# A change to a kernel

A Trainium2 kernel in Tile for eight cores. Each change is traced through the code before it is run; then its result is given, and at the end why.

## The inputs

From the reference program:

~~~python
D_MODEL = 2048
BATCH = 1
SEQ = 256
DEPTH = 2
N_MIXERS = 2
N_HEADS = 16
HEAD_DIM = D_MODEL // N_HEADS
DSA_KV_HEADS = 4
DSA_GROUP = N_HEADS // DSA_KV_HEADS
IDX_HEADS = 16
IDX_DIM = 128
TOPK_MAX = 256
Q_BLOCK = 128
D_FF = 5632
CONV_WIDTH = 3
ROPE_THETA = 10000.0
NORM_EPS = 1e-6
N_A_LAYERS = (DEPTH + 1) // 2
N_B_LAYERS = DEPTH // 2
DSA_Q_COLS = N_HEADS * HEAD_DIM
DSA_KV_COLS = DSA_KV_HEADS * HEAD_DIM
DSA_QI_COLS = IDX_HEADS * IDX_DIM
DSA_KI_COLS = IDX_DIM
DSA_WI_COLS = IDX_HEADS
DSA_IN_COLS = DSA_Q_COLS + 2 * DSA_KV_COLS + DSA_QI_COLS + DSA_KI_COLS + DSA_WI_COLS
kernel_name = "hybrid_stickbreaking_dsa_convffn"
_drawn_inputs = setup_float32
def setup_float32(seed: int = 0) -> dict:
    key = jax.random.key(0)
    ks = jax.random.split(key, 16)
    f32 = jnp.float32
    def nrm(k, shape, fan_in):
        return jax.random.normal(k, shape, f32) * (fan_in ** -0.5)
    def gain(k, shape):
        return 1.0 + 0.02 * jax.random.normal(k, shape, f32)
    return {
        "x": jax.random.normal(ks[0], (BATCH, SEQ, D_MODEL), f32),
        "attn_norm_g": gain(ks[1], (DEPTH, D_MODEL)),
        "ffn_norm_g": gain(ks[2], (DEPTH, D_MODEL)),
        "sb_w_qkv": nrm(ks[3], (N_A_LAYERS, D_MODEL, 3 * N_HEADS * HEAD_DIM), D_MODEL),
        "sb_w_o": nrm(ks[4], (N_A_LAYERS, N_HEADS * HEAD_DIM, D_MODEL), N_HEADS * HEAD_DIM),
        "dsa_w_in": nrm(ks[5], (N_B_LAYERS, D_MODEL, DSA_IN_COLS), D_MODEL),
        "dsa_q_norm_g": gain(ks[6], (N_B_LAYERS, HEAD_DIM)),
        "dsa_k_norm_g": gain(ks[7], (N_B_LAYERS, HEAD_DIM)),
        "dsa_ik_norm_g": gain(ks[8], (N_B_LAYERS, IDX_DIM)),
        "dsa_w_o": nrm(ks[9], (N_B_LAYERS, N_HEADS * HEAD_DIM, D_MODEL), N_HEADS * HEAD_DIM),
        "ffn_w_up": nrm(ks[10], (DEPTH, D_MODEL, 2 * D_FF), D_MODEL),
        "ffn_conv_w": nrm(ks[11], (DEPTH, CONV_WIDTH, 2 * D_FF), CONV_WIDTH),
        "ffn_conv_b": 0.01 * jax.random.normal(ks[12], (DEPTH, 2 * D_FF), f32),
        "ffn_w_down": nrm(ks[13], (DEPTH, D_FF, D_MODEL), D_FF),
    }
def setup_float32(seed=0):
    import zlib
    import numpy as np
    out = dict(_drawn_inputs(seed))
    spreads = {}
    factors = {'dsa_q_norm_g': 8.0, 'dsa_k_norm_g': 8.0, 'dsa_ik_norm_g': 3.512, 'ffn_conv_b': 3.808}
    for name, (base, spread) in spreads.items():
        noise = np.random.default_rng([zlib.crc32(name.encode()), seed]).standard_normal(out[name].shape)
        drawn = base * np.exp(spread * noise) if base else spread * noise
        out[name] = __import__('jax').numpy.asarray(drawn.astype(out[name].dtype))
    for name, factor in factors.items():
        out[name] = (out[name] * factor).astype(out[name].dtype)
    return out
def setup_inputs():
    return {k: jnp.asarray(v).astype(jnp.bfloat16) for k, v in setup_float32(0).items()}
~~~

## The kernel

This version passes the check below. Parts that the changes do not touch are left out, as marked.

~~~python
import math
import numpy as np
import concourse.bass as bass
from concourse import mybir
F32 = mybir.dt.float32
BF = mybir.dt.bfloat16
FP = mybir.dt.float16
ALU = mybir.AluOpType
ACT = mybir.ActivationFunctionType
AX = mybir.AxisListType
G = [list(range(8))]
AGB = 4
K1 = 5
EPS = 1e-6
NEG = -1.0e30
SC = 1.0 / math.sqrt(128.0)
def input_shard_spec():
    eight = ("core_a", "core_b", "hbm")
    return {
        "sb_w_o": (None, None, eight),
        "dsa_w_o": (None, None, eight),
        "ffn_w_down": (None, None, eight),
    }
def _consts():
# ... lines 25 to 33 left out
    c, s = np.cos(ang), np.sin(ang)
    cos = np.concatenate([c, c], 0)
    sin = np.concatenate([-s, s], 0)
    return np.concatenate([ident, ones, low, strict, nstrict, causal, cos, sin], 1).astype(np.float32)
def kernel(tc, ins, outs):
    nc = tc.nc
    out = outs[0]
    pid = nc.sync.partition_id()
    cst_d = nc.inline_tensor(_consts(), name="cst_tab")
    own_d = nc.inline_tensor(np.eye(8, dtype=np.float32), name="own_tab")
    idb_d = nc.inline_tensor(np.eye(128, dtype=np.float32).astype(mybir.dt.np(BF)), name="idb_tab")
    from contextlib import ExitStack
    es = ExitStack()
    with es:
        wp = es.enter_context(tc.sbuf_pool(name="wp", bufs=1))
        cp = es.enter_context(tc.sbuf_pool(name="cp", bufs=1))
        ap_ = es.enter_context(tc.sbuf_pool(name="ap", bufs=1))
        pp = es.enter_context(tc.psum_pool(name="pp", bufs=1))
        es.enter_context(tc.manual_schedule())
        def bank(name):
            return pp.tile([128, 512], F32, name=name, tag="mm", bufs=5)
        def small(name, dt=F32):
            return pp.tile([128, 2048 // mybir.dt.size(dt)], dt, name=name, tag="sm", bufs=3)
        nc.scalar.preload_act_table_set("natural_log_exp_and_others")
        x_d = ins["x"][0]
        xt = [ap_.tile([128, 2048], BF, name=f"xt{t}", tag="four", bufs=2) for t in range(2)]
        gst = cp.tile([25, 128], BF, name="gst")
        cst = cp.tile([128, 8 * 128 + 256], F32, name="cst")
        idb = cp.tile([128, 128], BF, name="idb")
        wqkv_d = ins["sb_w_qkv"][0]
        wbig = wp.tile([128, 16, 768], BF, name="wqkv", tag="win", bufs=1)
        def lqkv(j, eng):
            eng.dma_start(
                out=wbig[:, :, j * 256 : (j + 1) * 256],
                in_=wqkv_d[:, bass.ds(pid * 256 + j * 2048, 256)].rearrange("(k p) c -> p k c", p=128),
            )
        nc.scalar.dma_start(out=gst[0:16, :], in_=ins["attn_norm_g"][0].rearrange("(r p) -> r p", p=128))
        nc.scalar.dma_start(out=idb[:], in_=idb_d[:, :])
        nc.scalar.dma_start(out=cst[:, 0:256], in_=cst_d[:, 0:256])
        nc.sync.dma_start(out=xt[0][:], in_=x_d[0:128, :])
        lqkv(0, nc.sync)
        nc.sync.dma_start(out=xt[1][:], in_=x_d[128:256, :])
        lqkv(1, nc.sync)
        nc.sync.dma_start(out=cst[:, 256:1280], in_=cst_d[:, 256:1280])
        lqkv(2, nc.sync)
        xo_t = ap_.tile([128, 2, 256], BF, name="xo_t", tag="k1", bufs=K1)
        nc.sync.dma_start(out=xo_t[:], in_=x_d[:, bass.ds(pid * 256, 256)].rearrange("(b p) f -> p b f", p=128))
        def load_wo(name, eng):
            w = wp.tile([128, 16, 256], BF, name=name, tag="wo", bufs=1)
            eng.dma_start(out=w[:], in_=ins[name][0].rearrange("(k p) c -> p k c", p=128))
            return w
        wo0 = load_wo("sb_w_o", nc.sync)
        for n, r0 in (("attn_norm_g", 16), ("ffn_norm_g", 18)):
            l = 1 if n == "attn_norm_g" else 0
            nc.sync.dma_start(out=gst[r0 : r0 + 2, :], in_=ins[n][l, bass.ds(pid * 256, 256)].rearrange("(r p) -> r p", p=128))
        nc.sync.dma_start(out=gst[20:22, :], in_=ins["ffn_norm_g"][1, bass.ds(pid * 256, 256)].rearrange("(r p) -> r p", p=128))
        for r, n in ((22, "dsa_q_norm_g"), (23, "dsa_k_norm_g"), (24, "dsa_ik_norm_g")):
            nc.sync.dma_start(out=gst[r : r + 1, :], in_=ins[n][0:1, :])
        cstg = ap_.tile([11, 8, 128], BF, name="cstg", tag="t2", bufs=4)
        cw, cb = ins["ffn_conv_w"], ins["ffn_conv_b"]
        for half in range(2):
            off = pid * 704 + half * 5632
            nc.sync.dma_start(
                out=cstg[half * 5 : half * 5 + 5, 0:6, :],
                in_=cw[:, :, bass.ds(off, 640)].rearrange("l j (i p) -> i (l j) p", p=128),
            )
            nc.sync.dma_start(
                out=cstg[half * 5 : half * 5 + 5, 6:8, :],
                in_=cb[:, bass.ds(off, 640)].rearrange("l (i p) -> i l p", p=128),
            )
            nc.sync.dma_start(
                out=cstg[10:11, 0:6, half * 64 : half * 64 + 64],
                in_=cw[:, :, bass.ds(off + 640, 64)].rearrange("l j (i p) -> i (l j) p", p=64),
            )
            nc.sync.dma_start(
                out=cstg[10:11, 6:8, half * 64 : half * 64 + 64],
                in_=cb[:, bass.ds(off + 640, 64)].rearrange("l (i p) -> i l p", p=64),
            )
        pida = nc.scalar.partition_id()
        def load_up(l):
            w = wp.tile([128, 16, 1408], BF, name=f"up{l}", tag="up", bufs=1)
# ... lines 115 to 120 left out
            def chunk(c, half):
                if half == 0:
                    part(c * 352, 0, c * 352, 352)
                elif c == 0:
                    part(768, 1, 0, 352)
                else:
                    part(1120, 1, 352, 288)
                    part(704, 1, 640, 64)
            return w, [lambda c=c, h=h: chunk(c, h) for c in range(2) for h in range(2)]
        def load_down(l):
            d = ins["ffn_w_down"][l].rearrange("(r q) c -> r q c", q=704)
            w = wp.tile([128, 8, 5, 256], BF, name=f"dn{l}", tag="dn", bufs=1)
            m = wp.tile([128, 8, 256], BF, name=f"dnm{l}", tag="dnm", bufs=1)
            def chunk(c):
                if c < 4:
                    for r in (2 * c, 2 * c + 1):
                        nc.scalar.dma_start(out=w[:, r], in_=d[r, 0:640, :].rearrange("(i p) c -> p i c", p=128))
                else:
                    for u in range(2):
                        nc.scalar.dma_start(out=m[u * 64 : u * 64 + 64], in_=d[:, 640:704, :].rearrange("r p c -> p r c"))
            return (w, m), [lambda c=c: chunk(c) for c in range(5)]
        ident = cst[:, 0:128]
        ones = cst[:, 128:256]
# ... lines 144 to 149 left out
        epst = cp.tile([128, 1], F32, name="epst")
        nc.gpsimd.memset(epst[:], EPS)
        mine = cp.tile([128, 8], F32, name="mine")
        nc.sync.dma_start(out=mine[:], in_=own_d[bass.ds(pid, 1), :].to_broadcast([128, 8]))
        lneps = cp.tile([128, 1], F32, name="lneps")
        nc.gpsimd.memset(lneps[:], math.log(EPS))
        idh = cp.tile([128, 128], FP, name="idh")
        nc.vector.tensor_copy(idh[:], ident)
        gp = cp.tile([128, 25], F32, name="gp")
        tps = small("gtp", BF)
        nc.tensor.transpose(tps[:, 0:16], gst[0:16, :], idb[0:16, 0:16])
        nc.vector.tensor_copy(gp[:, 0:16], tps[:, 0:16])
        def at(shape, dt, name, tag, bufs):
            return ap_.tile(shape, dt, name=name, tag=tag, bufs=bufs)
        def exchange(dst, src, prep, tb, ns=4200):
            with tc.collective(replica_groups=G, shared_outs=[dst], sems=1, stream=tb) as cc:
                (recv,) = cc.sems
                prep()
                inc = cc.remote_dma_broadcast_einops(dst, src, remote_sem=recv, repeat="R p f -> S p R f")
                cc.wait_inc(recv, inc, acquire=[dst], expected_ns=ns)
        def mms(ps, pairs, start=True, stop=True):
            n = len(pairs)
            for i, (l, r) in enumerate(pairs):
                nc.tensor.matmul(ps, l, r, start=start and i == 0, stop=stop and i == n - 1)
        def split(dst_hi, dst_lo, src):
            nc.scalar.copy(dst_hi, src)
            nc.vector.tensor_tensor(dst_lo, src, dst_hi, ALU.subtract)
        def bcast_rstd(rs, name):
            dg = at([128, 128], F32, f"dg_{name}", "dg", 2)
            nc.vector.tensor_scalar(dg[:], ident, rs, None, ALU.mult)
            ps = small(f"bcp_{name}")
            nc.tensor.matmul(ps[:, 0:128], ones, dg[:], start=True, stop=True)
            bc = at([128, 128], F32, f"bc_{name}", "bc", 3)
            nc.vector.tensor_copy(bc[:], ps[:, 0:128])
            return bc
        def rstd_col(ss, name):
            rs = at([128, 1], F32, f"rs_{name}", "rs", 4)
            nc.scalar.activation(rs[:], ss, ACT.Ln, bias=epst[:], scale=1.0 / 2048.0)
            nc.scalar.activation(rs[:], rs[:], ACT.Exp, scale=-0.5)
            return rs
        def go(g, n=1):
            for _ in range(n):
                next(g)
        def fin(g):
            for _ in g:
                pass
# ... lines 196 to 199 left out
        def enter_t(tb, q):
            ps = small(f"xtp{tb}{q}", BF)
            xps[tb, q] = ps
            for i in range(4):
                k = q * 4 + i
                nc.tensor.transpose(ps[:, i * 128 : (i + 1) * 128], xt[tb][:, k * 128 : (k + 1) * 128], idb[:])
        def enter_e(tb, q):
# ... lines 207 to 212 left out
            for i in range(4):
# ... lines 214 to 216 left out
                )
        def enter_s(tb):
            ss = at([128, 1], F32, f"ss0_{tb}", "ss", 2)
            junk = at([128, 2048], BF, f"junk{tb}", "ag", AGB)
            nc.scalar.activation(junk[:], xt[tb][:], ACT.Square, accum_out=ss[:])
            rc0[tb] = rstd_col(ss[:], f"l0{tb}")
        def enter_bc(tb):
            bc0[tb] = bcast_rstd(rc0[tb][:], f"l0{tb}")
        gsw = cp.tile([128, 3], F32, name="gsw")
        tabc = cp.tile([128, 2, 2, 2, 128], FP, name="tabc")
        tabi = cp.tile([128, 2, 2, 128], F32, name="tabi")
        cvp = cp.tile([128, 8, 12], F32, name="cvp")
# ... lines 229 to 262 left out
        def qk0(tb, w):
            h = h0[tb]
            ps = bank(f"qk{w}ps{tb}")
            for j in range(2):
                c0 = w * 256 + j * 128
                mms(ps[:, j * 128 : (j + 1) * 128], [(wbig[:, k, c0 : c0 + 128], h[:, pr, k, :]) for pr, k in rhs0])
            if bc0[tb] is None:
                enter_bc(tb)
            q32 = at([128, 2, 128], F32, f"q32_{tb}{w}", "k1", K1)
            ps3 = ps[:, 0:256].rearrange("p (a b) -> p a b", a=2)
            nc.vector.scalar_tensor_tensor(q32[:], ps3, SC if w == 0 else 1.0, bc3(bc0[tb][:], 2), ALU.mult, ALU.mult)
            t = at([128, 2, 2, 128], FP, f"qk{tb}{w}", "qk", 4)
            split(t[:, 0], t[:, 1], q32[:])
            qk[tb][w] = t
# ... lines 277 to 284 left out
        O = [None, None]
        def attn0(tb):
            nst = tb + 1
            W = nst * 128
            def t2(name):
                return at([128, 2, 256], F32, f"{name}{tb}", "t2", 4)
            zp = bank(f"z{tb}")
            z = zp[:, 0 : 2 * W].rearrange("p (h s) -> p h s", h=2)
            for hh in range(2):
                for st in range(nst):
                    mms(
                        z[:, hh, st * 128 : st * 128 + 128],
                        [(qk[st][1][:, a, hh, :], qk[tb][0][:, b, hh, :]) for a, b in P3],
                    )
            az = t2("az")
            e = az
            dsl = slice(tb * 128, tb * 128 + 128)
            nc.scalar.activation(az[:, :, 0:W], z, ACT.Abs)
            nc.scalar.activation(e[:, :, 0:W], az[:, :, 0:W], ACT.Exp, scale=-1.0)
            nc.scalar.activation(e[:, :, 0:W], e[:, :, 0:W], ACT.Ln, bias=1.0)
            sp = t2("sp")
            nc.vector.scalar_tensor_tensor(sp[:, :, 0:W], z, 0.0, e[:, :, 0:W], ALU.max, ALU.add)
            nc.vector.tensor_tensor(sp[:, :, dsl], sp[:, :, dsl], bc3(strict, 2), ALU.mult)
            la = t2("la")
            nc.scalar.copy(la[:, :, 0:W], z)
            nc.vector.tensor_tensor(la[:, :, dsl], la[:, :, dsl], bc3(nstrict, 2), ALU.add)
            yield
            ctp = bank(f"ct{tb}")
            ct = ctp[:, 0 : 2 * W].rearrange("p (h s) -> p h s", h=2)
            for st in range(nst):
                prs = [(low, sp[:, :, st * 128 : st * 128 + 128])]
                if st < tb:
                    prs.append((ones, sp[:, :, dsl]))
                mms(ct[:, :, st * 128 : st * 128 + 128], prs)
            a = at([128, 2, 2, 256], FP, f"a{tb}", "t2", 4)
            for hh in range(2):
                nc.vector.tensor_tensor(la[:, hh, 0:W], la[:, hh, 0:W], ct[:, hh, :], ALU.subtract)
                nc.scalar.activation(la[:, hh, 0:W], la[:, hh, 0:W], ACT.Exp)
                nc.scalar.copy(a[:, 0, hh, 0:W], la[:, hh, 0:W])
            for hh in range(2):
                nc.vector.tensor_tensor(a[:, 1, hh, 0:W], la[:, hh, 0:W], a[:, 0, hh, 0:W], ALU.subtract)
            yield
            op = bank(f"o{tb}")
            for hh in range(2):
                mms(
                    op[:, hh * 128 : hh * 128 + 128],
                    [
                        (vv[st][:, x_, hh * 128 : hh * 128 + 128], a[:, y_, hh, st * 128 : st * 128 + 128])
                        for st in range(nst)
                        for x_, y_ in P3
                    ],
                )
            pay = at([128, 512], FP, f"opay{tb}", "k1", K1)
            ev = at([128, 8, 512], FP, f"oev{tb}", "ag", AGB)
            exchange(ev[:], pay[:], lambda: split(pay[:, 0:256], pay[:, 256:512], op[:, 0:256]), tb)
            O[tb] = lambda k, pr: ev[:, k // 2, pr * 256 + (k % 2) * 128 : pr * 256 + (k % 2) * 128 + 128]
            yield
        def wo(tb, w, npr, name):
            ps = [bank(f"wo_{name}{f}") for f in range(2)]
            for f in range(2):
                mms(
                    ps[f][:, 0:128],
                    [(w[:, k, f * 128 : f * 128 + 128], O[tb](k, pr)) for k in range(16) for pr in range(npr)],
                )
            return [p[:, 0:128] for p in ps]
        def send_x(parts, gcol, tb, name, pair, mid=None):
            xn = xown[tb]
            nf = 512 if pair else 256
            pay = at([128, nf // 2 + 1], F32, f"xpay_{name}", "xpay", 2)
            p16 = pay[:].bitcast(FP)
            ev = at([128, 8, nf // 2 + 1], F32, f"xev_{name}", "ag" if pair else "four", AGB if pair else 2)
            sq = at([128, 2, 128], F32, f"sq_{name}", "k1", K1)
            def prep():
                for f in range(2):
                    nc.vector.tensor_tensor(xn[:, f, :], parts[f], xown[tb][:, f, :], ALU.add)
                    nc.scalar.activation(sq[:, f, :], xn[:, f, :], ACT.Square)
                for f in range(2):
                    hi = p16[:, f * 128 : f * 128 + 128]
                    g = gp[:, gcol + f : gcol + f + 1]
                    nc.scalar.activation(hi, xn[:, f, :], ACT.Copy, scale=g)
                    if pair:
                        nc.vector.scalar_tensor_tensor(p16[:, 256 + f * 128 : 384 + f * 128], xn[:, f, :], g, hi, ALU.mult, ALU.subtract)
                if mid is not None:
                    mid()
                ps = small(f"ssp_{name}")
                mms(ps[:, 0:1], [(sq[:, f, :], ones[:, 0:1]) for f in range(2)])
                nc.vector.tensor_copy(pay[:, nf // 2 : nf // 2 + 1], ps[:, 0:1])
            exchange(ev[:], pay[:], prep, tb)
            e16 = ev[:].rearrange("p r f -> p (r f)").bitcast(FP)
            st_ = nf + 2
            def acc(k, pr):
                o = (k // 2) * st_ + pr * 256 + (k % 2) * 128
                return e16[:, o : o + 128]
            R = {"acc": acc}
            def recv():
                ss = at([128, 1], F32, f"ss_{name}", "ss", 2)
                nc.vector.tensor_reduce(ss[:], ev[:, :, nf // 2], AX.X, ALU.add)
                R["rs"] = rstd_col(ss[:], name)
            def recv_bc():
                R["bc"] = bcast_rstd(R["rs"][:], name)
            R["recv"], R["recv_bc"] = recv, recv_bc
            return R
        halos = [cp.tile([128, 11, 2], F32, name="halo0")]
        halo1 = cp.tile([128, 11, 2], FP, name="halo1")
        HB = {0: 0, 1: 1, 5: 2, 6: 3, 2: 4, 3: 5, 7: 6, 8: 7, 10: 8, 4: 9, 9: 10}
        ncb = cp.tile([128, 11], F32, name="ncb")
        PIECES = [((0, 1), (5, 2), (3, 4)), ((0, 1), (2, 3), (5, 4))]
        def ffn_up(l, tb, R, ws, npr, res):
# ... lines 393 to 402 left out
            def slot(i):
                if i == 5 or i == 2:
                    return 1, int(i == 2)
                return (0 if i < 2 else 2), (i in (1, 4)) * npr
# ... lines 407 to 411 left out
            def at_unit(q, fn):
                later.setdefault(q, []).append(fn)
            def stage1(q, last):
# ... lines 415 to 427 left out
                else:
                    nc.scalar.activation(c[:], ut[:, 2:130], ACT.Identity, bias=bias, scale=w(2))
                cv[j] = c
                at_unit(q + 1, lambda: stage2(q, j, ut, c, w))
            def stage2(q, j, ut, c, w):
                nc.vector.scalar_tensor_tensor(c[:], ut[:, 1:129], w(1), c[:], ALU.mult, ALU.add)
                nc.vector.scalar_tensor_tensor(c[:], ut[:, 0:128], w(0), c[:], ALU.mult, ALU.add)
                if j < 5:
                    gate(j, c[:], 128)
                elif j < 10:
                    glu(q, j - 5, cv[j][:], 128)
                else:
                    gate(5, c[0:64, :], 64)
                    vs = at([64, 128], F32, f"vs{l}{tb}", "lo", 1)
                    nc.scalar.copy(vs[:], c[64:128, :])
                    at_unit(q + 2, lambda: glu(q + 1, 5, vs[:], 64))
            def gate(i, g, np_):
                s = at([128, 128], F32, f"s{l}{tb}{i}", "sl", 3)
                se = s[0:np_, :]
                nc.scalar.activation(se, g, ACT.Exp, scale=-1.0)
                nc.scalar.activation(se, se, ACT.Ln, bias=1.0)
                nc.scalar.activation(se, se, ACT.Exp, scale=-1.0)
                sg[i] = (s, g)
            def glu(q, i, v, np_):
                s, g = sg.pop(i)
                se = s[0:np_, :]
                p, s0 = piece(i)
                nc.vector.tensor_tensor(se, se, g, ALU.mult)
                if npr == 1 and np_ == 128:
                    nc.vector.tensor_tensor(p[:, s0, :], se, v, ALU.mult)
                else:
                    nc.vector.tensor_tensor(se, se, v, ALU.mult)
                    nc.scalar.copy(p[0:np_, s0, :], se)
                    at_unit(q + 2, lambda: low_part(i, s, p, s0, np_))
                if i in (1, 2):
                    at_unit(q + 2, lambda: gather(i - 1, lambda: None))
            def low_part(i, s, p, s0, np_):
                if np_ == 128:
                    nc.vector.tensor_tensor(p[:, s0 + 1, :], s[:], p[:, s0, :], ALU.subtract)
                else:
                    nc.vector.tensor_tensor(s[0:64, :], s[0:64, :], p[0:64, s0, :], ALU.subtract)
                    nc.scalar.copy(p[64:128, s0, :], s[0:64, :])
            def gather(pi, prep):
                n = 2 * npr if pi != 1 else npr + 1
                t = piece(PIECES[l][pi][0])[0]
                ev = at([128, 8, n, 128], FP, f"pv{l}{tb}{pi}", "ag", AGB)
                exchange(ev[:].rearrange("p r s t -> p r (s t)"), t[:, 0:n, :].rearrange("p s t -> p (s t)"), prep, tb)
                res.append((ev, n))
            def vec(q):
                if q == 0:
# ... lines 478 to 485 left out
            for q, j in enumerate(order):
                pso = bank(f"up{l}{tb}{q}")[:, 0:128]
                psb[j] = pso
                mms(pso, [(lhs(k, j), acc(k, pr)) for k in range(16) for pr in range(npr)])
                if q < 10:
                    vec(q)
                    yield
            def prep():
                vec(10)
                for q in range(11, 15):
                    for fn in later.pop(q, []):
                        fn()
            gather(2, prep)
            yield
        dgw = cp.tile([128, 11, 3, 128], FP, name="dgw")
        def diag(j):
            for x in range(3):
                nc.scalar.activation(dgw[:, j, x, :], ident, ACT.Copy, scale=cvp[:, 3 + x, j : j + 1])
        class Up1:
# ... lines 505 to 507 left out
            def slot(self, i):
                pi = 0 if i < 2 else (1 if i < 4 else 2)
                if pi not in self.src:
                    self.src[pi] = at([128, 2, 128], FP, f"pd{self.tb}{pi}", "pc", 2)
                return self.src[pi], ({5: 0, 4: 1}[i] if pi == 2 else i % 2)
            def mm(self, G):
                acc, ws = self.R["acc"], self.ws
                ps = bank(f"up1{self.tb}{G[0]}")
                for n, j in enumerate(G):
                    o = 640 if j == 10 else (j // 5) * 768 + (j % 5) * 128
                    mms(ps[:, n * 128 : n * 128 + 128], [(ws[:, k, o : o + 128], acc(k, 0)) for k in range(16)])
                return ps
            def ev(self, G, ps):
                n, tb = len(G), self.tb
                ut = at([128, 4, 130], FP, f"ug{tb}{G[0]}", "ug", 4)
                bc = bc3(self.R["bc"][:], n)
                nc.vector.tensor_tensor(
                    ut[:, 0:n, 2:130], ps[:, 0 : n * 128].rearrange("p (a b) -> p a b", a=n), bc, ALU.mult
                )
                st = HB[G[1]] - HB[G[0]] if n > 1 else 1
                h = halo1[:, HB[G[0]] : HB[G[0]] + (n - 1) * st + 1 : st, :]
                if tb == 0:
                    nc.vector.memset(ut[:, 0:n, 0:2], 0.0)
                    nc.vector.tensor_copy(h, ut[:, 0:n, 128:130])
                else:
                    nc.vector.tensor_copy(ut[:, 0:n, 0:2], h)
                return ut
            def cv(self, G, ut):
                c = small(f"cv1{self.tb}{G[0]}")
                for n, j in enumerate(G):
                    mms(c[:, n * 128 : n * 128 + 128], [(dgw[:, j, x, :], ut[:, n, x : x + 128]) for x in range(3)])
                return c
            def gate(self, G, c, sg):
                ng = sum(1 for j in G if j < 5 or j == 10)
                if ng == 0:
                    return
                s = at([128, 2, 128], F32, f"sg{self.tb}{G[0]}", "t2", 4)
                m = 64 if G[0] == 10 and ng == 1 else 128
                for n in range(ng):
                    j = G[n]
                    mj = 64 if j == 10 else 128
                    nc.scalar.activation(s[0:mj, n, :], c[0:mj, n * 128 : n * 128 + 128], ACT.Exp, bias=ncb[0:mj, j : j + 1], scale=-1.0)
                    if mj == 64 and ng > 1:
                        nc.scalar.copy(s[64:128, n, :], ident[64:128, :])
                nc.scalar.activation(s[0:m, 0:ng, :], s[0:m, 0:ng, :], ACT.Ln, bias=1.0)
                nc.scalar.activation(s[0:m, 0:ng, :], s[0:m, 0:ng, :], ACT.Exp, scale=-1.0)
                for n in range(ng):
                    j = G[n]
                    mj = 64 if j == 10 else 128
                    nc.vector.scalar_tensor_tensor(
                        s[0:mj, n, :], c[0:mj, n * 128 : n * 128 + 128], cvp[0:mj, 7, j : j + 1], s[0:mj, n, :], ALU.add, ALU.mult
                    )
                    sg[5 if j == 10 else j] = s[0:mj, n, :]
                    if j == 10:
                        vs = at([64, 128], F32, f"vs1{self.tb}", "lo", 1)
                        nc.scalar.activation(vs[:], c[64:128, n * 128 : n * 128 + 128], ACT.Identity, bias=cvp[64:128, 7, 10:11])
                        p, s0 = self.slot(5)
                        nc.vector.tensor_tensor(s[0:64, n, :], s[0:64, n, :], vs[:], ALU.mult)
                        nc.scalar.copy(p[0:64, s0, :], s[0:64, n, :])
                        nc.vector.tensor_tensor(s[0:64, n, :], s[0:64, n, :], p[0:64, s0, :], ALU.subtract)
                        nc.scalar.copy(p[64:128, s0, :], s[0:64, n, :])
            def val(self, G, c, sg):
                for n, j in enumerate(G):
                    if 5 <= j < 10:
                        p, s0 = self.slot(j - 5)
                        nc.vector.scalar_tensor_tensor(
                            p[:, s0, :], c[:, n * 128 : n * 128 + 128], cvp[:, 7, j : j + 1], sg.pop(j - 5), ALU.add, ALU.mult
                        )
            def gather(self, pi, prep):
                ev = at([128, 8, 2, 128], FP, f"pv1{self.tb}{pi}", "ag", AGB)
                t = self.src[pi]
                exchange(ev[:].rearrange("p r s t -> p r (s t)"), t[:].rearrange("p s t -> p (s t)"), prep, self.tb, 3000)
                self.res.append((ev, 2))
        def up1_packed(U):
            groups = [[0, 1, 5, 6], [2, 3, 7, 8], [10, 4, 9]]
            ps = []
            for G in groups:
                ps.append(U.mm(G))
                yield
            U.R["recv"]()
            U.R["recv_bc"]()
            for pi, G in enumerate(groups):
                ut = U.ev(G, ps[pi])
                c = U.cv(G, ut)
                U.slot(PIECES[1][pi][0])
                def prep():
                    sg = {}
                    U.gate(G, c, sg)
                    U.val(G, c, sg)
                U.gather(pi, prep)
                yield
        def up1_stream(U):
            groups = [[0, 5], [1, 6], [2, 7], [3, 8], [10], [4], [9]]
            send = {1: 0, 3: 1}
            sg = {}
            prev = None
            def rest(G, ps):
                ut = U.ev(G, ps)
                c = U.cv(G, ut)
                U.gate(G, c, sg)
                U.val(G, c, sg)
            for n, G in enumerate(groups):
                ps = U.mm(G)
                if n == 0:
                    U.R["recv"]()
                    U.R["recv_bc"]()
                if prev is not None:
                    rest(*prev)
                    if n - 1 in send:
                        U.gather(send[n - 1], lambda: None)
                prev = (G, ps)
                if n < len(groups) - 1:
                    yield
            U.gather(2, lambda: rest(*prev))
            yield
        def wslots(l, pi, r, npr):
            w, m = DN[l]
            out_ = []
            sl = 0
            for i in PIECES[l][pi]:
                if i == 5:
                    out_.append((sl, m[:, r, :]))
                    sl += 1
                else:
                    for pr in range(npr):
                        out_.append((sl, w[:, r, i, :]))
                        sl += 1
            return out_
        def down0(tb, res, parts):
            ps = [bank(f"dn{tb}{f}") for f in range(2)]
            for pi in range(3):
                ev, n = res[pi]
                for f in range(2):
                    mms(
                        ps[f][:, 0:128],
                        [
                            (w[:, f * 128 : f * 128 + 128], ev[:, r, s, :])
                            for r in range(8)
                            for s, w in wslots(0, pi, r, 2)
                        ],
                        start=pi == 0,
                        stop=pi == 2,
                    )
                    if pi == 2:
                        parts.append(ps[f][:, 0:128])
                yield
        qi, ki, wic = [None, None], [None, None], [None, None]
        q1, k1, v1 = [[None, None], [None, None]], [None, None], [None, None]
        def swap_rope(ps, tb, slot, name):
# ... lines 657 to 659 left out
            t1 = at([128, 128], F32, f"t1_{name}", "r5", 4)
            if slot is None:
                ct_, st_ = cosT[:, tb * 128 : tb * 128 + 128], sinT[:, tb * 128 : tb * 128 + 128]
            else:
                ct_, st_ = tabi[:, tb, 0, :], tabi[:, tb, 1, :]
            nc.vector.tensor_tensor(t1[:], ps, ct_, ALU.mult)
            nc.vector.tensor_tensor(sw[:], sw[:], st_, ALU.mult)
            nc.vector.tensor_tensor(t1[:], t1[:], sw[:], ALU.add)
            return t1
        def head_sq(ps, name):
            sq = at([128, 128], F32, f"hsq_{name}", "r5", 4)
            nc.scalar.activation(sq[:], ps, ACT.Square)
            return sq
        def head_rms(sq, n, R, r):
            sp_ = small("hss")
            nc.tensor.matmul(sp_[:, 0 : n * 128], ones, sq, start=True, stop=True)
            e2 = R["e2"][:] if n == 1 else bc3(R["e2"][:], n)
            sp3 = sp_[:, 0 : n * 128]
            if n > 1:
# ... lines 679 to 681 left out
            nc.scalar.activation(r, r, ACT.Exp, scale=-0.5)
            return r
        kp2 = [(k, pr) for k in range(16) for pr in range(2)]
        def idx(tb, R, pay_out):
            acc = R["acc"]
            nst = tb + 1
            W = nst * 128
            psw = small(f"wi{tb}")
            mms(psw[:, 0:16], [(acc(k, pr), win[:, k, 384:400]) for k, pr in kp2])
            wc = at([128, 2], F32, f"wic{tb}", "wi", 2)
            wm = at([128, 2, 8], F32, f"wim{tb}", "wim", 2)
            nc.vector.tensor_tensor(wm[:], psw[:, 0:16].rearrange("p (r h) -> p h r", h=2), mine[:].unsqueeze(1).to_broadcast([128, 2, 8]), ALU.mult)
            nc.vector.tensor_reduce(wc[:], wm[:], AX.X, ALU.add)
            ps = bank(f"ip{tb}")
            pk = ps[:, 0:128]
            mms(pk, [(win[:, k, 256:384], acc(k, pr)) for k, pr in kp2])
            R["recv"]()
            R["recv_bc"]()
            e2 = at([128, 128], F32, f"e2_{tb}", "b2", 2)
            nc.scalar.activation(e2[:], R["bc"][:], ACT.Ln)
            nc.scalar.activation(e2[:], e2[:], ACT.Exp, bias=lneps[:], scale=-2.0)
            R["e2"] = e2
            sq = head_sq(pk, f"i{tb}")
            rr = swap_rope(pk, tb, 2, f"i{tb}")
            yield
            t = at([128, 2, 2, 128], FP, f"qi{tb}", "qk", 4)
            kt = at([128, 2, 128], FP, f"ki{tb}", "ki", 2)
            ki[tb] = kt
            r = at([128, 2, 256], F32, f"rl{tb}", "t2", 4)
            for hh in range(2):
                p = bank(f"iq{tb}{hh}")[:, 0:128]
                mms(p, [(win[:, k, hh * 128 : hh * 128 + 128], acc(k, pr)) for k, pr in kp2])
                if hh == 0:
                    hr = head_rms(sq[:], 1, R, at([128, 128], F32, f"hr_i{tb}", "r5", 4)[:])
                    nc.vector.tensor_tensor(rr[:], rr[:], hr, ALU.mult)
                    split(kt[:, 0, :], kt[:, 1, :], rr[:])
                    yield
                rq = swap_rope(p, tb, None, f"q{tb}{hh}")
                split(t[:, 0, hh, :], t[:, 1, hh, :], rq[:])
            yield
            def score(hh):
                lg = bank(f"lg{tb}{hh}")
                for st in range(nst):
                    o = st * 128
                    mms(lg[:, o : o + 128], [(t[:, a, hh, :], ki[st][:, b, :]) for a, b in P3])
                return lg
            pay = at([128, 256], F32, f"scp{tb}", "k1", K1)
            ev = at([128, 8, W], F32, f"sev{tb}", "ag", AGB)
            def prep():
                for hh in range(2):
                    lg = score(hh)
                    nc.scalar.activation(r[:, hh, 0:W], lg[:, 0:W], ACT.Relu)
                nc.vector.tensor_scalar(pay[:, 0:W], r[:, 0, 0:W], wc[:, 0:1], None, ALU.mult)
                nc.vector.scalar_tensor_tensor(pay[:, 0:W], r[:, 1, 0:W], wc[:, 1:2], pay[:, 0:W], ALU.mult, ALU.add)
            exchange(ev[:], pay[:, 0:W], prep, tb)
            pay_out.append(ev)
            yield
        SB = [None, None]
        def topk(tb, ev):
            W = (tb + 1) * 128
            sc = at([128, 256], F32, f"sc{tb}", "k1", K1)
            s_ = sc[:, 0:W]
            nc.vector.tensor_reduce(s_, ev[:].rearrange("p r f -> p f r"), AX.X, ALU.add)
            dsl = slice(tb * 128, tb * 128 + 128)
            nc.vector.tensor_tensor(sc[:, dsl], sc[:, dsl], causal, ALU.add)
            yield
            wk = at([128, 256], F32, f"wk{tb}", "k1", K1)
            m8 = at([128, 8], F32, f"m8_{tb}", "m8", 2)
            cur = sc
            for it in range(8):
                nc.vector.max(m8[:], cur[:, 0:W])
                if it < 7:
                    nc.vector.match_replace(wk[:, 0:W], m8[:], cur[:, 0:W], -3.0e38)
                    cur = wk
                yield
            th = at([128, 1], F32, f"th{tb}", "th", 2)
            nc.vector.tensor_scalar(th[:], m8[:, 7:8], -1.0e29, None, ALU.max)
            sb = at([128, 256], F32, f"sb{tb}", "v0", 2)
            nc.vector.tensor_scalar(sb[:, 0:W], s_, th[:], NEG, ALU.is_lt, ALU.mult)
            SB[tb] = sb
            yield
        def vproj1(tb, R):
            ps = bank(f"v1p{tb}")
            mms(ps[:, 0:128], [(R["acc"](k, 0), win[:, k, 400:528]) for k in range(16)])
            v = at([128, 128], FP, f"v1_{tb}", "v1", 2)
            nc.scalar.activation(v[:], ps[:, 0:128], ACT.Copy, scale=R["rs"][:])
            v1[tb] = v
        def qkproj1(tb, R):
            ps = bank(f"qp{tb}")
            for n, c0 in enumerate((528, 656, 784)):
                mms(ps[:, n * 128 : n * 128 + 128], [(win[:, k, c0 : c0 + 128], R["acc"](k, 0)) for k in range(16)])
                yield
            p3 = ps[:, 0:384].rearrange("p (a b) -> p a b", a=3)
            t3 = lambda nm: at([128, 3, 128], F32, f"{nm}_q{tb}", "t2", 4)
            sq, sw, t1 = t3("sq"), t3("sw"), t3("t1")
            nc.scalar.activation(sq[:], p3, ACT.Square)
            nc.scalar.copy(sw[0:64], p3[64:128])
            nc.scalar.copy(sw[64:128], p3[0:64])
            for cs, (dst, src) in enumerate(((t1, p3), (sw, sw[:]))):
                nc.vector.tensor_tensor(dst[:, 0:2, :], src[:, 0:2, :], bc3(tabc[:, tb, 0, cs, :], 2), ALU.mult)
                nc.vector.tensor_tensor(dst[:, 2, :], src[:, 2, :], tabc[:, tb, 1, cs, :], ALU.mult)
            yield
            hr = t3("hr")
            head_rms(sq[:].rearrange("p a b -> p (a b)"), 3, R, hr[:])
            nc.vector.tensor_tensor(t1[:], t1[:], sw[:], ALU.add)
            t = at([128, 3, 128], FP, f"qk1_{tb}", "q1", 2)
            nc.vector.tensor_tensor(t[:], t1[:], hr[:], ALU.mult)
            q1[tb] = [t[:, 0, :], t[:, 1, :]]
            k1[tb] = t[:, 2, :]
            yield
        def attn1(tb):
            nst = tb + 1
            W = nst * 128
            ps = small(f"s1{tb}")
            s3 = ps[:, 0 : 2 * W].rearrange("p (h s) -> p h s", h=2)
            for hh in range(2):
                for st in range(nst):
                    nc.tensor.matmul(s3[:, hh, st * 128 : st * 128 + 128], q1[tb][hh], k1[st], start=True, stop=True)
            yield
            sb = SB[tb]
            sm = at([128, 2, 256], F32, f"sm{tb}", "t2", 4)
            mx = at([128, 6], F32, f"mx{tb}", "mx", 2)
            p = at([128, 2, 256], FP, f"p{tb}", "k1", K1)
            rc = at([128, 2], F32, f"rcp{tb}", "rcp", 2)
            dg = at([128, 2, 128], FP, f"pdg{tb}", "pdg", 1)
            for hh in range(2):
                nc.vector.tensor_tensor(sm[:, hh, 0:W], s3[:, hh, :], sb[:, 0:W], ALU.add)
                nc.vector.tensor_reduce(mx[:, hh : hh + 1], sm[:, hh, 0:W], AX.X, ALU.max)
                nc.vector.tensor_scalar(mx[:, 2 + hh : 3 + hh], mx[:, hh : hh + 1], -SC, None, ALU.mult)
                nc.scalar.activation(
                    p[:, hh, 0:W], sm[:, hh, 0:W], ACT.Exp, bias=mx[:, 2 + hh : 3 + hh], scale=SC, accum_out=mx[:, 4 + hh : 5 + hh]
                )
            for hh in range(2):
                nc.vector.reciprocal(rc[:, hh : hh + 1], mx[:, 4 + hh : 5 + hh])
                nc.vector.tensor_scalar(dg[:, hh, :], idh[:], rc[:, hh : hh + 1], None, ALU.mult)
            yield
            pt = at([128, 2, 256], FP, f"pt{tb}", "k1", K1)
            op = small(f"o1{tb}")
            tp = [small(f"ptp{tb}{hh}") for hh in range(2)]
            pay = at([128, 256], FP, f"op1{tb}", "k1", K1)
            ev = at([128, 8, 256], FP, f"oe1{tb}", "ag", AGB)
            def prep():
                for hh in range(2):
                    for st in range(nst):
                        o = st * 128
                        nc.tensor.matmul(tp[hh][:, o : o + 128], p[:, hh, st * 128 : st * 128 + 128], dg[:, hh, :], start=True, stop=True)
                    (nc.scalar.copy if hh == 0 else nc.vector.tensor_copy)(pt[:, hh, 0:W], tp[hh][:, 0:W])
                for hh in range(2):
                    o = hh * 128
                    mms(op[:, o : o + 128], [(v1[st][:], pt[:, hh, st * 128 : st * 128 + 128]) for st in range(nst)])
                nc.scalar.copy(pay[:], op[:, 0:256])
            exchange(ev[:], pay[:], prep, tb, 3500)
            O[tb] = lambda k, pr: ev[:, k // 2, (k % 2) * 128 : (k % 2) * 128 + 128]
            yield
        def down1(tb, res):
            ps = bank(f"fd{tb}")
            for pi in range(3):
                ev, n = res[pi]
                mms(
                    ps[:, 0:256],
                    [(ev[:, r, s, :], w) for r in range(8) for s, w in wslots(1, pi, r, 1)],
                    start=pi == 0,
                    stop=pi == 2,
                )
                if pi == 0:
                    for f in range(2):
                        nc.tensor.matmul(ps[:, f * 128 : f * 128 + 128], xown[tb][:, f, :], ident, start=False, stop=False)
                yield
            yo = at([128, 256], BF, f"yo{tb}", "yo", 2)
            ya = at([128, 8, 256], BF, f"ya{tb}", "ag", AGB)
            exchange(ya[:], yo[:], lambda: nc.scalar.copy(yo[:], ps[:, 0:256]), tb, 3000)
            nc.sync.dma_start(out=out[0, tb * 128 : (tb + 1) * 128, :].rearrange("p (r f) -> p r f", r=8), in_=ya[:])
            yield
        DN = [None, None]
        for q in range(3):
            enter_t(0, q)
        for q in range(4):
            enter_e(0, q)
            if q == 0:
                enter_t(0, 3)
        enter_s(0)
        qk0(0, 0)
        qk0(0, 1)
        A, B = attn0(0), attn0(1)
        for q in range(3):
            enter_t(1, q)
        go(A)
        for q in range(3):
            enter_e(1, q)
        up0, lu0 = load_up(0)
        DN[0], ld0 = load_down(0)
        lu0[0]()
        v0(0)
        enter_t(1, 3)
        enter_e(1, 3)
        go(A)
        lu0[1]()
        enter_s(1)
        qk0(1, 0)
        go(A)
        qk0(1, 1)
        params()
        go(B)
        lu0[2]()
        pw = wo(0, wo0, 2, "l00")
        RA = send_x(pw, 18, 0, "f00", True)
        go(B)
        v0(1)
        go(B)
        wi_d = ins["dsa_w_in"][0]
        win = wp.tile([128, 16, 912], BF, name="win1", tag="win", bufs=1)
        kva = nc.scalar.snap(pida // 2)
        def lwin(dst0, n, off):
            nc.scalar.dma_start(out=win[:, :, dst0 : dst0 + n], in_=wi_d[:, bass.ds(off, n)].rearrange("(k p) c -> p k c", p=128))
        def lki():
            nc.scalar.dma_start(out=win[:, :, 256:400], in_=wi_d[:, 5120:5264].rearrange("(k p) c -> p k c", p=128))
        lw = [
            lki,
            lambda: lwin(0, 256, pida * 256 + 3072),
            lambda: lwin(400, 128, kva * 128 + 2560),
            lambda: lwin(784, 128, kva * 128 + 2048),
            lambda: lwin(528, 256, pida * 256),
        ]
        resA, resB = [], []
        UA = ffn_up(0, 0, RA, up0, 2, resA)
        go(UA, 2)
        lu0[3]()
        go(UA, 2)
        pw = wo(1, wo0, 2, "l01")
        RB = send_x(pw, 18, 1, "f01", True)
        for c in range(5):
            go(UA)
            ld0[c]()
            diag(2 * c)
            diag(2 * c + 1)
        diag(10)
        fin(UA)
        UB = ffn_up(0, 1, RB, up0, 2, resB)
        pA, pB = [], []
        DA = down0(0, resA, pA)
        go(DA)
        go(UB)
        go(DA)
        lw[0]()
        go(DA)
        XA = send_x(pA, 16, 0, "a10", True, mid=lambda: go(UB))
        lw[1]()
        go(UB)
        go(UB)
        lw[2]()
        go(UB)
        lw[3]()
        go(UB)
        evA, evB = [], []
        IA = idx(0, XA, evA)
        go(IA)
        lw[4]()
        go(UB)
        go(IA)
        wo1 = load_wo("dsa_w_o", nc.scalar)
        go(UB)
        go(IA)
        go(UB)
        go(UB)
        go(IA)
        fin(UB)
        up1, lu1 = load_up(1)
        DB = down0(1, resB, pB)
        go(DB)
        fin(topk(0, evA[0]))
        go(DB)
        go(DB)
        DN[1], ld1 = load_down(1)
        XB = send_x(pB, 16, 1, "a11", True)
        vproj1(0, XA)
        QA = qkproj1(0, XA)
        go(QA, 4)
        lu1[0]()
        lu1[1]()
        IB = idx(1, XB, evB)
        S = attn1(0)
        go(IB)
        go(IB)
        fin(QA)
        go(S)
        go(IB)
        lu1[2]()
        vproj1(1, XB)
        go(IB)
        QB = qkproj1(1, XB)
        go(QB, 3)
        go(S)
        go(QB)
        go(S)
        fin(QB)
        lu1[3]()
        TB = topk(1, evB[0])
        go(TB, 3)
        pw = wo(0, wo1, 1, "l10")
        R1 = send_x(pw, 20, 0, "f10", False)
        for c in range(5):
            ld1[c]()
        SBn = attn1(1)
        go(SBn)
        fin(TB)
        res1A, res1B = [], []
        V1 = up1_packed(Up1(0, R1, up1, res1A))
        go(V1, 3)
        go(SBn)
        go(SBn)
        go(V1)
        pw = wo(1, wo1, 1, "l11")
        R2 = send_x(pw, 20, 1, "f11", False)
        fin(V1)
        D1 = down1(0, res1A)
        go(D1)
        V2 = up1_stream(Up1(1, R2, up1, res1B))
        go(V2, 2)
        go(D1)
        go(V2, 3)
        fin(V2)
        fin(D1)
        fin(down1(1, res1B))
~~~

## The check

Each version is built for the chip and then run in the instruction-level simulator with its race detector on. The run must end, and the outputs must be finite and agree with the reference within bounds. A version can fail by a data race, a semaphore race, a deadlock, NaN or inf, wrong values, a read of memory that it has not written, or a refusal by the build. The simulator fills memory that was never written with NaN and refuses most reads of bytes that still belong to an earlier tile. Tile gives a tile its slot at its first write; tiles of one tag take their slots in the order in which the code first writes them, while other ready work may be reordered; a deadlock over slots is found when the kernel is built. The race detector takes semaphore waits and drains, with what follows from them, as order. Queue order serves between TensorE's matmuls and transposes, except in the row-tile case below; on another engine it does not order a compute instruction's write after an earlier compute instruction's read, whatever the distance. It also counts as data races, when nothing orders them, two engines on one PSUM bank and 32-partition quadrant, reads included; two matmuls from different row tiles of one tiling mode into one bank and quadrant; and two Pool instructions in which different Q7 cores both read or both write the same 16 partitions, the cores being counted from each operand's start partition. A wait on an engine's compute instruction covers its earlier compute instructions. Most reads of SBUF or PSUM bytes last written under another tensor's name are refused, padding included.

## Change 1, to the kernel above

~~~diff
--- before.py
+++ after.py
@@ -55,6 +55,11 @@
         def small(name, dt=F32):
             return pp.tile([128, 2048 // mybir.dt.size(dt)], dt, name=name, tag="sm", bufs=3)
         nc.scalar.preload_act_table_set("natural_log_exp_and_others")
+        wz = cp.tile([128, 128], BF, name="wz")
+        nc.gpsimd.memset(wz[:], 0.0)
+        wps = bank("warm")
+        for i in range(30):
+            nc.tensor.matmul(wps[:, 0:128], wz[:], wz[:], start=True, stop=True)
         x_d = ins["x"][0]
         xt = [ap_.tile([128, 2048], BF, name=f"xt{t}", tag="four", bufs=2) for t in range(2)]
         gst = cp.tile([25, 128], BF, name="gst")
@@ -72,8 +77,8 @@
         nc.scalar.dma_start(out=cst[:, 0:256], in_=cst_d[:, 0:256])
         nc.sync.dma_start(out=xt[0][:], in_=x_d[0:128, :])
         lqkv(0, nc.sync)
+        lqkv(1, nc.sync)
         nc.sync.dma_start(out=xt[1][:], in_=x_d[128:256, :])
-        lqkv(1, nc.sync)
         nc.sync.dma_start(out=cst[:, 256:1280], in_=cst_d[:, 256:1280])
         lqkv(2, nc.sync)
         xo_t = ap_.tile([128, 2, 256], BF, name="xo_t", tag="k1", bufs=K1)
@@ -533,11 +538,11 @@
                     nc.vector.tensor_copy(ut[:, 0:n, 0:2], h)
                 return ut
             def cv(self, G, ut):
-                c = small(f"cv1{self.tb}{G[0]}")
+                c = (bank if self.tb == 0 else small)(f"cv1{self.tb}{G[0]}")
                 for n, j in enumerate(G):
                     mms(c[:, n * 128 : n * 128 + 128], [(dgw[:, j, x, :], ut[:, n, x : x + 128]) for x in range(3)])
                 return c
-            def gate(self, G, c, sg):
+            def gate(self, G, c):
                 ng = sum(1 for j in G if j < 5 or j == 10)
                 if ng == 0:
                     return
@@ -551,6 +556,9 @@
                         nc.scalar.copy(s[64:128, n, :], ident[64:128, :])
                 nc.scalar.activation(s[0:m, 0:ng, :], s[0:m, 0:ng, :], ACT.Ln, bias=1.0)
                 nc.scalar.activation(s[0:m, 0:ng, :], s[0:m, 0:ng, :], ACT.Exp, scale=-1.0)
+                return s
+            def gate2(self, G, c, s, sg):
+                ng = sum(1 for j in G if j < 5 or j == 10)
                 for n in range(ng):
                     j = G[n]
                     mj = 64 if j == 10 else 128
@@ -586,39 +594,50 @@
                 yield
             U.R["recv"]()
             U.R["recv_bc"]()
+            yield
+            uts = [U.ev(G, p) for G, p in zip(groups, ps)]
+            cs = [U.cv(G, ut) for G, ut in zip(groups, uts)]
+            yield
+            ss = [U.gate(G, c) for G, c in zip(groups, cs)]
             for pi, G in enumerate(groups):
-                ut = U.ev(G, ps[pi])
-                c = U.cv(G, ut)
                 U.slot(PIECES[1][pi][0])
                 def prep():
                     sg = {}
-                    U.gate(G, c, sg)
-                    U.val(G, c, sg)
+                    U.gate2(G, cs[pi], ss[pi], sg)
+                    U.val(G, cs[pi], sg)
                 U.gather(pi, prep)
-                yield
+            yield
         def up1_stream(U):
             groups = [[0, 5], [1, 6], [2, 7], [3, 8], [10], [4], [9]]
             send = {1: 0, 3: 1}
             sg = {}
-            prev = None
-            def rest(G, ps):
-                ut = U.ev(G, ps)
-                c = U.cv(G, ut)
-                U.gate(G, c, sg)
-                U.val(G, c, sg)
+            N = len(groups)
+            ps, cs, ss = {}, {}, {}
+            def front(n):
+                ut = U.ev(groups[n], ps[n])
+                cs[n] = U.cv(groups[n], ut)
+                ss[n] = U.gate(groups[n], cs[n])
+            def back(n):
+                U.gate2(groups[n], cs[n], ss[n], sg)
+                U.val(groups[n], cs[n], sg)
+                if n in send:
+                    U.gather(send[n], lambda: None)
             for n, G in enumerate(groups):
-                ps = U.mm(G)
+                ps[n] = U.mm(G)
                 if n == 0:
                     U.R["recv"]()
                     U.R["recv_bc"]()
-                if prev is not None:
-                    rest(*prev)
-                    if n - 1 in send:
-                        U.gather(send[n - 1], lambda: None)
-                prev = (G, ps)
-                if n < len(groups) - 1:
+                if n >= 1:
+                    front(n - 1)
+                if n >= 2:
+                    back(n - 2)
+                if n < N - 1:
                     yield
-            U.gather(2, lambda: rest(*prev))
+            def prep():
+                front(N - 1)
+                back(N - 2)
+                back(N - 1)
+            U.gather(2, prep)
             yield
         def wslots(l, pi, r, npr):
             w, m = DN[l]
@@ -860,6 +879,7 @@
             if q == 0:
                 enter_t(0, 3)
         enter_s(0)
+        enter_s(1)
         qk0(0, 0)
         qk0(0, 1)
         A, B = attn0(0), attn0(1)
@@ -876,7 +896,6 @@
         enter_e(1, 3)
         go(A)
         lu0[1]()
-        enter_s(1)
         qk0(1, 0)
         go(A)
         qk0(1, 1)
@@ -912,14 +931,13 @@
         for c in range(5):
             go(UA)
             ld0[c]()
-            diag(2 * c)
-            diag(2 * c + 1)
-        diag(10)
         fin(UA)
         UB = ffn_up(0, 1, RB, up0, 2, resB)
         pA, pB = [], []
         DA = down0(0, resA, pA)
         go(DA)
+        for j in range(5):
+            diag(j)
         go(UB)
         go(DA)
         lw[0]()
@@ -927,20 +945,26 @@
         XA = send_x(pA, 16, 0, "a10", True, mid=lambda: go(UB))
         lw[1]()
         go(UB)
+        diag(5)
         go(UB)
         lw[2]()
+        diag(6)
         go(UB)
         lw[3]()
+        diag(7)
         go(UB)
         evA, evB = [], []
         IA = idx(0, XA, evA)
         go(IA)
         lw[4]()
+        diag(8)
         go(UB)
         go(IA)
         wo1 = load_wo("dsa_w_o", nc.scalar)
+        diag(9)
         go(UB)
         go(IA)
+        diag(10)
         go(UB)
         go(UB)
         go(IA)
@@ -950,55 +974,52 @@
         go(DB)
         fin(topk(0, evA[0]))
         go(DB)
+        vproj1(0, XA)
+        QA = qkproj1(0, XA)
+        go(QA, 3)
         go(DB)
         DN[1], ld1 = load_down(1)
         XB = send_x(pB, 16, 1, "a11", True)
-        vproj1(0, XA)
-        QA = qkproj1(0, XA)
-        go(QA, 4)
+        fin(QA)
         lu1[0]()
+        S = attn1(0)
+        go(S, 2)
         lu1[1]()
+        go(S)
         IB = idx(1, XB, evB)
-        S = attn1(0)
+        go(IB)
+        lu1[2]()
         go(IB)
         go(IB)
-        fin(QA)
-        go(S)
+        pw = wo(0, wo1, 1, "l10")
         go(IB)
-        lu1[2]()
+        R1 = send_x(pw, 20, 0, "f10", False)
         vproj1(1, XB)
-        go(IB)
         QB = qkproj1(1, XB)
-        go(QB, 3)
-        go(S)
-        go(QB)
-        go(S)
         fin(QB)
         lu1[3]()
         TB = topk(1, evB[0])
         go(TB, 3)
-        pw = wo(0, wo1, 1, "l10")
-        R1 = send_x(pw, 20, 0, "f10", False)
         for c in range(5):
             ld1[c]()
         SBn = attn1(1)
         go(SBn)
-        fin(TB)
         res1A, res1B = [], []
         V1 = up1_packed(Up1(0, R1, up1, res1A))
         go(V1, 3)
+        fin(TB)
         go(SBn)
         go(SBn)
-        go(V1)
+        go(V1, 2)
         pw = wo(1, wo1, 1, "l11")
         R2 = send_x(pw, 20, 1, "f11", False)
         fin(V1)
         D1 = down1(0, res1A)
-        go(D1)
         V2 = up1_stream(Up1(1, R2, up1, res1B))
         go(V2, 2)
         go(D1)
-        go(V2, 3)
+        go(V2, 2)
+        go(D1)
         fin(V2)
         fin(D1)
         fin(down1(1, res1B))
~~~

### Trace

1. The hunks in diff order.
   - Setup: new `wz` (pool `cp`, 256 B per partition), a Pool memset, and 30 matmuls into `bank("warm")` (tag `mm`, 5 slots).
   - `lqkv(1, nc.sync)` goes before the load of `xt[1]`.
   - `cv`: for tb 0 its result moves from tag `sm` (3) to tag `mm` (5).
   - `gate` is cut into `gate` (returns `s`, tag `t2`) and `gate2`.
   - `up1_packed`: all evacuations, all convolutions and all gates run before three gathers (tags `ug`, `mm`, `t2`, `pc`, `ag`).
   - `up1_stream`: `front` and `back` run one group apart.
   - `enter_s(1)` moves before `qk0(0, 0)` (`ag`, `ss`, `rs`).
   - The `diag` calls spread out over the UB phase.
   - The tail is reordered: QA before XB, attn1(0) before idx(1), `wo` l10 and R1 earlier, `fin(TB)` later, D1 later.

2. Warm-up. The memset writes all 128x128 of `wz` under that name before any matmul reads it. The operands are bf16 in SBUF and the output is fp32 in PSUM, 128 columns, inside one bank. Are the 30 writes to one bank a race? They all use the same full array tile, and the Trainium skill's TensorE page says MATMULs start and complete in program order. Nothing reads `wps`. Each matmul has `start=True`, so has_written bits left over matter only to a later group, and `mms` begins its groups with start. The slot frees after matmul 30. This closes.

3. DMA order. `wbig` and `xt[1]` are different tiles, and only arrival order changes. Consumers wait through tracked dependencies.

4. `enter_s(1)` moved up. It reads `xt[1]`, which was loaded at setup, and `epst`, memset at setup. `junk1` takes an `ag` slot and is finished after the one Square. `ss` has 2 slots and tb 0 and 1 take one each; `rs` has 4. `qk0(1, 0)` still calls `enter_bc(1)`, which reads `rc0[1]`, now set earlier. `enter_e` is partly left out. If `h0` uses `ag`, the count is h0_0, junk0, junk1, h0_1, which is four, with both junks self-releasing.

5. `gate`/`gate2`. Does anything after the cut use a name defined before it? `ng` is recomputed, `mj` is computed in the loop, and `m` is used only in `gate`. For `[9]`, ng=0: `gate` returns None and `gate2` loops zero times, never touching `s`. For `[10]`, `m` is 64, as written. For `[10, 4, 9]`, `s[64:128, 0]` is filled from `ident`, so the 128-row Ln reads written bytes.

6. `up1_packed`, yields. `go(V1, 3)` runs the three `U.mm`. `go(V1, 2)` runs recv/recv_bc, then the ev and cv lists. `fin(V1)` runs gates and gathers. The counts agree.
   Tag `mm`: ps0..ps2 hold 3. `uts` is built in full before `cs`, so the three ps banks are read before the first cv write in code order; cs then holds 3. `wo(1, wo1, 1, "l11")` adds 2, for 5 of 5. Does wo need a cs bank freed? No: 3+2 fits, and the wo banks are read in R2's prep before `fin(V1)`. The next `mm` tile comes after `fin(V1)` has read all cs.
   Tag `ug`: 3 live of 4. The widest cv tile is 4x128 fp32 = 512 columns, one bank.
   Tag `t2`: three `s` live of 4; `sm1` was finished in SBn's second step.
   Tag `pc`: pd00, pd01, then pd02 waits for the first send, which is earlier in code.
   `prep` closes over `pi`, but `exchange` calls it inside the same iteration, so the late binding is harmless.

7. `up1_stream` by hand.
   n=0: mm, recv, recv_bc. n=1: front(0). n=2: front(1), back(0). n=3: front(2), back(1), gather 0, with both columns of piece 0 written by j=5 and j=6. n=5: front(4), back(3), gather 1. n=6: front(5), back(4). Then prep: front(6), back(5), back(6).
   `gather(2, prep)` reads `self.src[2]` before calling prep. Does it exist? back(4) ran `gate2([10])`, which calls `slot(5)`, and that sets src[2]. Column 0 comes from j=10, column 1 from `val([9])`, which pops `sg[4]` set by back(5). Good.
   Tag `sm`: at most two cs are live when a third could be taken, so 3 suffices. `ps` dictionary entries hold only Python names; a slot frees after its accessors.

8. `ag` across the tail, 4 slots. xev_a10 is last read by QA. The pv tiles of B are last read by the third `go(DB)`, before XB's xev_a11. Then oe10, sev1, oe11. At sev1, the live set is xev_a11, oe10 (read by wo l10, before that go), sev1. At oe11, xev_a11 has been read by QB and sev1 by topk.
   Packed: oe11 is read by wo l11 before `fin(V1)`; then pv100, pv101, pv102. pv110 (n=3) makes four at most; `go(D1)` has already read pv100. The second `go(D1)` reads pv101, then pv111 and pv112 give 102, 110, 111, 112: exactly four. `fin(D1)` reads pv102 before ya0 is written. Is D1's third read stuck behind pv112? No, pv112 needs only the two slots already released.

9. idx(1) and its neighbours. IB gets four `go`, matching four yields, so `evB[0]` exists before `topk(1, ...)`. XA's recv ran in idx(0), so `rs` and `e2` exist for vproj1(0) and QA; XB's run in IB's first step, before vproj1(1) and QB. `go(QA, 3)` performs only matmuls, so qp0 plus the two dn banks is 3 of 5. `fin(QA)` takes four `t2` tiles, all done before `sm0`. S needs `q1[0]`, `k1[0]`, `v1[0]`, `SB[0]`: all set. S's third step takes op and two tp in `sm`, 3 of 3, with s10 already read.
   After IB's third step no idx bank is open; wo takes 2 and the two lg tiles 2. `wo(0, wo1, ...)` reads `O[0]`, set by S. R1 reads the wo parts and xown[0].

10. Late `fin(TB)`. `go(SBn)` before it only runs score matmuls; `sb = SB[tb]` is read in the second step, after `fin(TB)`. s11 holds one `sm` bank meanwhile and V1's first three steps use none. In `k1`, sc1 and wk1 are live, and p1, pt1, op11 follow their last reads.

11. `diag`. The indices are 0..4, 5, 6, 7, 8, 9, 10: all eleven, before V1's cv. They read `cvp` (params is left out, but called earlier) and `ident`. Writing after `fin(UA)` disturbs nothing, since only Up1's `cv` uses `dgw`.

12. Bank conflicts. In packed form, ACT reads cs[1] while DVE may read cs[0]: different banks. Within one cs bank the ACT reads in `gate` and DVE reads in `gate2` remain tracked accesses of one tile, which Tile serializes by bank. `halo1`: V1 writes all 11 entries before V2 reads. Exchanges on one stream follow program order, and every core runs the same order. SBUF grows only by `wz`.

13. Weighing. The riskiest new access is the first write of cs for tb 0 in tag `mm` beside ps and wo; the list order of `uts` before `cs` and the 3+2 count close it. The `ag` peak of four closes on the second `go(D1)` before pv111. No fault was followed to failure; what remains is slot pressure in left-out lines. The forecast is a pass.

Verdict before the run: it passes the check (chance of passing: 84 in 100).

### Result

The version passed the check.

## Why change 1 passed

A near version deadlocked:

~~~text
concourse.bass_interp.DeadlockException: Deadlock detected!
Tile ssp_f11_3569 (needed by I-3570, InstMatmult from kernel.py::178) is waiting for a slot of tag 'sm' of pool 'pp' (bufs=3); all of that tag's slots are held by cv100_3488, cv1010_3514, cv102_3501.
If the tiles on a line above must be live at the same time, raise bufs= for their tag or give some of them another tag.
Core 0, ins I-3571, InstMatmult from kernel.py::178 deadlocked waiting for instruction I-3570, InstMatmult from kernel.py::178 to start in instruction I-3571
[cut]
~~~

From that version to this one:

~~~diff
--- before.py
+++ after.py
@@ -539,5 +539,5 @@
                 return ut
             def cv(self, G, ut):
-                c = small(f"cv1{self.tb}{G[0]}")
+                c = (bank if self.tb == 0 else small)(f"cv1{self.tb}{G[0]}")
                 for n, j in enumerate(G):
                     mms(c[:, n * 128 : n * 128 + 128], [(dgw[:, j, x, :], ut[:, n, x : x + 128]) for x in range(3)])
~~~

Likely weakest place: three convolution results of block 0 stay alive across a yield. `cs = [U.cv(G, ut) for G, ut in zip(groups, uts)]` runs in the second step of `go(V1, 2)`. Their readers, `gate`, `gate2` and `val`, are issued only in `fin(V1)`. Between the two, `send_x(pw, 20, 1, "f11", False)` must take `small(f"ssp_{name}")`.

Tag `sm` has `bufs=3`. In the near version all three slots were held by cv100, cv102 and cv1010. `ssp_f11` waited for a slot that only later instructions could release, and the message names exactly those tiles.

The only differing line, `c = (bank if self.tb == 0 else small)(...)`, moves the three to `mm` with `bufs=5`. The full `uts` list has already read the three `ps` banks, so 3 cs plus 2 wo banks make 5, and `sm` is free for ssp_f11. The wo banks are read in R2's `prep`, and the next `mm` tile comes after `fin(V1)`.

The stream form keeps `small` safely: `back(n - 2)` follows `front(n - 1)`, so two of its results are live at most.

On a chip. No chip run of this version is shown, and a pass in the simulator leaves that open.

The trace in hindsight. The forecast was right. Step 6 decided it with "3+2 fits", though it never named ssp_f11, the `sm` tile that the move to `mm` serves; step 13 ranked the same access first. One count is false: step 8 says "pv112 needs only the two slots already released". pv112 needs one; by then three have been freed, by oe11, pv100 and pv101, and pv110 and pv111 take two of them. The four live tiles it lists are correct. Step 4's `ag` count rests on a guess about the left-out `enter_e`, and step 11 rests on the left-out `params`. The pass settles both doubts for this build and simulator run, as well as the `ag` peak.

To carry over. When a reordering keeps several PSUM tiles alive across a yield, count each tag's live tiles against its `bufs` together with every tile the code issued in between must take, such as the small result in a send's `prep`.
